# A change to a kernel

A Trainium2 kernel in raw Bass. Each change is traced through the code before it is run; then its result is given, and at the end why.

## The inputs

From the reference program:

~~~python
D_MODEL = 1024
BATCH = 1
SEQ = 1024
DEPTH = 1
CHUNK = 64
MIX_WIDTH = D_MODEL
CONV_WIDTH = MIX_WIDTH // 2
CONV_KERNEL = 31
HGRN_WIDTH = MIX_WIDTH - CONV_WIDTH
HGRN_HEAD_DIM = 128
HGRN_HEADS = HGRN_WIDTH // HGRN_HEAD_DIM
IN_WIDTH = 2 * CONV_WIDTH + 4 * HGRN_WIDTH
D_FF = -(-8 * D_MODEL // (3 * 256)) * 256
N_MOD = 6
EPS = 1e-6
kernel_name = "hymba_conformer_hgrn2_adaln_block"
_drawn_inputs = setup_inputs
def setup_inputs(seed: int = 0) -> dict:
    key = jax.random.key(seed)
    ks = jax.random.split(key, 20)
    nrm = lambda k, shape, s: jax.random.normal(k, shape, jnp.float32) * s
    gain = lambda k, shape: 1.0 + nrm(k, shape, 0.05)
    return {
        "x": nrm(ks[0], (BATCH, SEQ, D_MODEL), 1.0),
        "c": nrm(ks[1], (BATCH, D_MODEL), 1.0),
        "w_ada": nrm(ks[2], (DEPTH, D_MODEL, N_MOD * D_MODEL), D_MODEL ** -0.5),
        "b_ada": nrm(ks[3], (DEPTH, N_MOD * D_MODEL), 0.02),
        "g_pre_mix": gain(ks[4], (DEPTH, D_MODEL)),
        "g_post_mix": gain(ks[5], (DEPTH, D_MODEL)),
        "w_in": nrm(ks[6], (DEPTH, D_MODEL, IN_WIDTH), D_MODEL ** -0.5),
        "conv_w": nrm(ks[7], (DEPTH, CONV_KERNEL, CONV_WIDTH), CONV_KERNEL ** -0.5),
        "conv_b": nrm(ks[8], (DEPTH, CONV_WIDTH), 0.02),
        "conv_ln_g": gain(ks[9], (DEPTH, CONV_WIDTH)),
        "conv_ln_b": nrm(ks[10], (DEPTH, CONV_WIDTH), 0.02),
        "hgrn_lower_bounds": nrm(ks[11], (DEPTH, HGRN_WIDTH), 0.1),
        "hgrn_norm_g": gain(ks[12], (DEPTH, HGRN_HEAD_DIM)),
        "w_out": nrm(ks[13], (DEPTH, MIX_WIDTH, D_MODEL), MIX_WIDTH ** -0.5),
        "g_pre_ffn": gain(ks[14], (DEPTH, D_MODEL)),
        "g_post_ffn": gain(ks[15], (DEPTH, D_MODEL)),
        "w_ffn_in": nrm(ks[16], (DEPTH, D_MODEL, 2 * D_FF), D_MODEL ** -0.5),
        "w_ffn_out": nrm(ks[17], (DEPTH, D_FF, D_MODEL), D_FF ** -0.5),
    }
def setup_inputs(seed=0):
    import zlib
    import numpy as np
    out = dict(_drawn_inputs(seed))
    spreads = {}
    factors = {'conv_b': 6.503, 'conv_ln_g': 2.985, 'conv_ln_b': 8.0, 'hgrn_norm_g': 3.073}
    for name, (base, spread) in spreads.items():
        noise = np.random.default_rng([zlib.crc32(name.encode()), seed]).standard_normal(out[name].shape)
        drawn = base * np.exp(spread * noise) if base else spread * noise
        out[name] = __import__('jax').numpy.asarray(drawn.astype(out[name].dtype))
    for name, factor in factors.items():
        out[name] = (out[name] * factor).astype(out[name].dtype)
    return out
~~~

## The kernel

This version passes the check below. Parts that the changes do not touch are left out, as marked.

~~~python
from contextlib import ExitStack
import concourse.bass as bass
from concourse import mybir
F32 = mybir.dt.float32
F32R = mybir.dt.float32r
BF16 = mybir.dt.bfloat16
I32 = mybir.dt.int32
ALU = mybir.AluOpType
ACT = mybir.ActivationFunctionType
AX_X = mybir.AxisListType.X
ds = bass.ds
P = 128
D = 1024
S = 1024
KT = D // P
TT = S // P
HALF = 512
CHUNK = 64
TAPS = 31
HEADS = 4
CT = 4
FFT = 22
FB = FFT // 2
D_FF = FFT * P
EPS = 1e-6
HALVES = [1, 2, 4, 8, 16, 32, 64]
RAW = 2
WS = 3
N_IN = 6 * 4
N_OUT = KT
N_FFN = 3 * FFT
N_CHUNKS = N_IN + N_OUT + N_FFN
ROW_C, ROW_GPRE1, ROW_GPOST1, ROW_GPRE2, ROW_GPOST2 = 0, 8, 16, 24, 32
ROW_BADA, ROW_CB, ROW_LNG, ROW_LNB, ROW_LB, ROW_NG, ROWS = 40, 88, 92, 96, 100, 104, 105
CONV_KINDS = (("gate", 4), ("val", 0), ("i", 16), ("f", 12), ("q", 8))
CHUNKS = [(kind, t, base + t) for t in range(4) for kind, base in CONV_KINDS] + [("og", t, 20 + t) for t in range(4)]
SLOTS = ["VT", "VT", "M", "DIAG", "DIAG"] + ["S"] * 7 + ["KDT", "KDT", "C", "C", "O", "O", "OT", "OT"]
ACT_SLOTS = ("VT", "KDT", "O", "OT")
PLACES = [0, 1, 2, 4, 5, 7, 10, 13, 16, 19, 22, 25, 27, 28, 30, 31, 33, 34, 38, 39]
PLACES_LAST = [0, 0, 1, 3, 4, 6, 8, 9, 11, 13, 14, 16, 18, 19, 20, 21, 24, 25, 30, 31]
U_AT = 16
ADA_OPS = [(), (), (0, 1), (2, 3, 4), (5, 6, 7)]
TAPS_BEHIND = [0] * 17 + [1] * 9 + [2, 2, 2, 2, 2, 2, 2, 2, 3, 3, 3, 2, 2, 2]
TAPS_LEFT = [3, 3, 2, 2] + [1] * 12
TAPS_LEFT_LAST = [2] * 10 + [1, 1]
VEC_LOADS = 12
CREDIT = 1
LN_DVE = 3 * CT
class Tally:
    def __init__(self, eng, sem):
        self.eng, self.sem, self.n = eng, sem, 0
    def done(self, instruction):
        instruction.then_inc(self.sem, 1)
        self.n += 1
    def wait(self, behind=0):
        self.eng.wait_ge(self.sem, self.n - behind)
# ... lines 57 to 61 left out
def slot_count(kinds, n):
    return sum(SLOTS[m] in kinds for m in range(n))
A_HEAD = slot_count(ACT_SLOTS, len(SLOTS))
D_HEAD = len(SLOTS) - A_HEAD
def build(nc, t_in, out):
    x_d = t_in["x"].rearrange("a (i p) d -> (a p) i d", p=P)
    out_d = out.rearrange("a (i p) d -> (a p) i d", p=P)
    w_ada_d = t_in["w_ada"].rearrange("l (kt p) n -> (l p) kt n", p=P)
# ... lines 70 to 74 left out
    with ctx:
        def sem(name):
            return ctx.enter_context(nc.semaphore(name))
        def group(specs):
            made = []
            with ExitStack() as place:
                for name, shape, dt in specs:
                    made.append(place.enter_context(nc.sbuf_tensor(name, shape, dt)))
            return made
        def keep(name, shape, dt=F32):
            return ctx.enter_context(nc.sbuf_tensor(name, shape, dt))
        ident = keep("ident", [P, P])
        ones = keep("ones", [P, P])
        masks = keep("masks", [P, len(HALVES), P // 2])
        rows_a = keep("rows_a", [ROWS, P])
        rows_b = keep("rows_b", [TAPS * CT, P])
        vec = keep("vec", [P, ROWS])
        conv_w_col = keep("conv_w_col", [P, TAPS * CT])
        mod = keep("mod", [P, 48])
        cond = keep("cond", [P, KT])
        gs = keep("gs", [P, 2, KT])
        gg = keep("gg", [P, 2, KT])
        lb_tmp = keep("lb_tmp", [P, 4, HEADS])
        one_less_lb = keep("one_less_lb", [P, HEADS])
        ss = keep("ss", [P, 4, TT])
        rs = keep("rs", [P, 4, TT])
        ggb = keep("ggb", [P, D])
        raw = keep("raw", [P, RAW, D])
        w_hi = keep("w_hi", [P, WS, D], F32R)
        w_lo = keep("w_lo", [P, WS, D], F32R)
        ada0, = group([("ada0", [P, KT, 2 * D], F32)])
        ha_hi = keep("ha_hi", [P, 4, S], F32R)
        ha_lo = keep("ha_lo", [P, 4, S], F32R)
        hb_hi = keep("hb_hi", [P, 4, S], F32R)
        hb_lo = keep("hb_lo", [P, 4, S], F32R)
        x0, acc0, full0 = group([("x0", [P, TT, D], F32), ("acc0", [P, 2 * D], F32), ("full0", [P, 2, HALF], F32)])
        qk, f, tt, vt, v, pmat, kdt, state, on, ot, y4, og, ada, acc, sg, u = group([
            ("qk", [P, 2, S], F32), ("f", [P, S], F32), ("tt", [P, S], F32), ("vt", [P, S], F32),
            ("v", [P, TT, P], F32), ("pmat", [P, TT, P], F32), ("kdt", [P, TT, P], F32), ("state", [P, TT, P], F32),
# ... lines 114 to 125 left out
        pair = [ctx.enter_context(nc.psum_tensor(f"pair{i}", [P, S], F32)) for i in range(4)]
        def bank(i):
            return pair[i // 2][:, (i % 2) * HALF:(i % 2 + 1) * HALF]
        consts_ready = sem("consts_ready")
        vec_loaded = sem("vec_loaded")
        vec_turned = sem("vec_turned")
        vec_ready = sem("vec_ready")
        cond_ready = sem("cond_ready")
        x_loaded = [sem(f"x_loaded{i}") for i in range(4)]
        x1_loaded = [sem(f"x1_loaded{i}") for i in range(4)]
        ada0_loaded = [sem(f"ada0_loaded{i}") for i in range(KT)]
        ada0_used = sem("ada0_used")
        mod0_summed = sem("mod0_summed")
        mod_ready = sem("mod_ready")
        ss_ready = sem("ss_ready")
        xs_ready = sem("xs_ready")
        turned = sem("turned")
        full_ready = sem("full_ready")
        full_act = sem("full_act")
        hi_ready = sem("hi_ready")
        h_ready = sem("h_ready")
        raw_loaded = [sem(f"raw_loaded{i}") for i in range(RAW)]
        w_split = sem("w_split")
        w_used = sem("w_used")
# ... lines 150 to 197 left out
        def slot_bank(n):
            return bank(6 + n % 2)
        def chunk_freed(g):
            kind, t, _ = CHUNKS[g]
            if kind == "val":
                return u_evac, t + 1
            return chunk_evac, sum(k != "val" for k, _, _ in CHUNKS[:g + 1])
# ... lines 205 to 213 left out
        OUT_K = [4, 5, 6, 0, 1, 2, 3, 7]
        def turn_group(g):
            return g % KT, g // KT
        def out_pair(i):
            return pair[i + 2 if i < 2 else i % 2]
        def modulated(call, g):
            return full_act if g % 2 else full_ready, 8 * call + g // 2 + 1
        passed = sem("passed")
        loop_hi = sem("loop_hi")
        def apart(eng, *waits):
            for s_, n in waits:
                eng.wait_ge(s_, n)
            eng.sem_inc(passed, 1)
        block = ctx.enter_context(nc.Block())
        @block.sync
        def _(sp):
            a = lambda t, n: t.rearrange("l (r c) -> (l r) c", c=P)
            for row, name, n in ((ROW_C, "c", 8), (ROW_GPRE1, "g_pre_mix", 8), (ROW_GPOST1, "g_post_mix", 8),
                                 (ROW_GPRE2, "g_pre_ffn", 8), (ROW_GPOST2, "g_post_ffn", 8),
                                 (ROW_BADA, "b_ada", 48), (ROW_CB, "conv_b", 4), (ROW_LNG, "conv_ln_g", 4),
                                 (ROW_LNB, "conv_ln_b", 4), (ROW_LB, "hgrn_lower_bounds", 4),
                                 (ROW_NG, "hgrn_norm_g", 1)):
                sp.dma_start(rows_a[row:row + n, :], a(t_in[name], n)).then_inc(vec_loaded, 16)
            sp.dma_start(rows_b[:, :], t_in["conv_w"].rearrange("l j (t c) -> (l j t) c", c=P)).then_inc(vec_loaded, 16)
            for kt in range(2, KT):
                sp.dma_start(ada0[:, kt, :], w_ada_d[:, kt, 0:2 * D]).then_inc(ada0_loaded[kt], 16)
            for i in range(4):
                sp.dma_start(x0[:, 2 * i:2 * i + 2, :], x_d[:, 2 * i:2 * i + 2, :]).then_inc(x_loaded[i], 16)
            def load(g, src, ready):
                if ready is not None:
                    apart(sp, (w_split, ready))
                sp.dma_start(raw[:, g % RAW, :] if src.shape[1] != KT else
                             raw[:, g % RAW, :].rearrange("p (kt c) -> p kt c", kt=KT), src
                             ).then_inc(raw_loaded[g % RAW], 16)
            def load_chunk(g):
                ready = g - 1 if g >= RAW else None
                if g < N_IN:
                    base = CHUNKS[g][2]
                    load(g, w_in_d[:, :, base * P:(base + 1) * P], ready)
                else:
                    n = g - N_IN
                    load(g, w_out_d[:, OUT_K[n]:OUT_K[n] + 1, :], ready)
            def load_ada(n):
                if n >= 32:
                    return
                if n >= 2:
                    if (n - 2) % KT == 0:
                        sp.wait_ge(ada_product, n - 1)
                    else:
                        sp.wait_ge(ada_added, added(n - 2))
                t, j = divmod(n, KT)
                sp.dma_start(ada[:, n % 2, :], w_ada_d[:, j, (t + 2) * D:(t + 3) * D]).then_inc(ada_loaded[n % 2], 16)
            for g in range(RAW):
                load_chunk(g)
            load_ada(0)
            load_ada(1)
            for g in range(RAW, 4):
                load_chunk(g)
            for g in range(N_IN):
                if g + 4 < N_IN + WS:
                    load_chunk(g + 4)
# ... lines 275 to 296 left out
            for i in range(TT):
                if i < TT - 1:
                    sp.wait_ge(tail_done, TT + i + 1)
                else:
                    sp.wait_ge(last_done, 1)
                sp.dma_start(out_d[:, i, :], x1[:, i, :]).then_inc(out_stored, 16)
            sp.wait_ge(out_stored, 16 * TT)
        @block.gpsimd
        def _(pool):
            me = Tally(pool, pool_self)
            me.done(pool.memset(ident[:, :], 0.0))
            pool.memset(ones[:, :], 1.0).then_inc(consts_ready, 1)
            me.done(pool.memset(masks[:, :, :], 1.0))
            me.wait()
            pool.affine_select(out=ident[:, :], in_=ident[:, :], compare_op=ALU.not_equal, fill=1.0, base=0,
                               pattern=[[-1, P]], channel_multiplier=1).then_inc(consts_ready, 1)
            for n, half in enumerate(HALVES):
                blocks = P // (2 * half)
                m = masks[:, n, :].rearrange("s (b c) -> s b c", c=half)
                me.done(pool.affine_select(out=m, in_=m, compare_op=ALU.is_ge, fill=0.0, base=0,
                                           pattern=[[-2 * half, blocks], [0, half]], channel_multiplier=1))
                me.wait()
                me.done(pool.affine_select(out=m, in_=m, compare_op=ALU.is_ge, fill=0.0, base=half - 1,
                                           pattern=[[2 * half, blocks], [0, half]], channel_multiplier=-1))
            me.wait()
            pool.sem_inc(consts_ready, 1)
            def split(j, loads, free, to=None, after_ring=False):
                apart(pool, (raw_loaded[j % RAW], loads), *([(w_used, free)] if free is not None else []),
                      *([(ring_free, 1)] if after_ring else []))
                hi, lo = to if to is not None else (w_hi[:, j % WS, :], w_lo[:, j % WS, :])
                src = raw[:, j % RAW, :]
                me.done(pool.tensor_copy(hi, src))
                me.wait()
                pool.tensor_tensor(lo, src, hi, ALU.subtract).then_inc(w_split, 1)
            def low(g):
# ... lines 332 to 334 left out
            def split_at(g):
                split(g, 16 * (g // RAW + 1), None if g < WS else g - WS + 1)
            def add_ada(n):
                pool.wait_ge(ada_product, n + 1)
                if n % KT > 1:
                    pool.wait_ge(ada_added, added(n) - 1)
                pool.tensor_tensor(acc[:, :], acc[:, :], ada[:, n % 2, :], ALU.add).then_inc(ada_added, 1)
            def mix_head(t):
                pool.wait_ge(act_slots, A_HEAD * (t + 1))
                pool.wait_ge(*chunk_freed(20 + t))
                pool.tensor_tensor(ot[:, t, :], ot[:, t, :], og[:, :], ALU.mult).then_inc(mix_ready, 1)
            for g in range(WS):
                split_at(g)
            pool.wait_ge(h_ready, 16)
            pool.memset(pmat[:, :, :], 0.0).then_inc(p_clear, 1)
            for g in range(N_IN):
                if g > 20:
# ... lines 352 to 393 left out
        def _(act):
            me = Tally(act, act_self)
            def root_mean_square(src, junk, col, which, count):
                me.done(act.activation(junk, src, ACT.Square, accum_out=ss[:, which, col:col + 1]))
                me.wait()
                return act.activation(rs[:, which, col:col + 1], ss[:, which, col:col + 1], ACT.Sqrt,
                                      scale=1.0 / count, bias=EPS)
            for kt in range(2):
                act.dma_start(ada0[:, kt, :], w_ada_d[:, kt, 0:2 * D]).then_inc(ada0_loaded[kt], 16)
            act.wait_ge(vec_ready, 2)
            act.activation(cond[:, :], vec[:, ROW_C:ROW_C + KT], ACT.Silu).then_inc(cond_ready, 1)
            act.activation(lb_tmp[:, 1, :], lb_tmp[:, 0, :], ACT.Exp).then_inc(cond_ready, 1)
            def hi_parts(call, full, groups):
                for g in groups:
                    kt, half = turn_group(g)
                    if g % 2:
                        act.wait_ge(turned, 16 * call + g + 1)
                        if g > 1:
                            act.wait_ge(h_ready, 16 * call + g - 1)
                        act.activation(full[:, 1, :], bank(4 * call + g % 4), ACT.Identity, scale=gs[:, call, kt:kt + 1],
                                       bias=mod[:, 24 * call + kt:24 * call + kt + 1]).then_inc(full_act, 1)
                    act.wait_ge(*modulated(call, g))
                    dst = (ha_hi if kt < 4 else hb_hi)[:, kt % 4, half * HALF:(half + 1) * HALF]
                    act.activation(dst, full[:, g % 2, :], ACT.Copy).then_inc(hi_ready, 1)
            for i in range(TT):
                act.wait_ge(x_loaded[i // 2], 16)
                root_mean_square(x0[:, i, :], pair[2][:, :], i, 0, D).then_inc(ss_ready, 1)
            hi_parts(0, full0, range(16))
            act.wait_ge(vec_ready, 3)
            def high(g):
                act.wait_ge(raw_loaded[g % RAW], 16 * (g // RAW + 1))
                act.wait_ge(w_used, g - WS + 1)
                act.activation(w_hi[:, g % WS, :], raw[:, g % RAW, :], ACT.Copy).then_inc(hi_done, 1)
            def evacuate(g):
                kind, t, _ = CHUNKS[g]
                src = pair[g % 2][:, :]
                if kind == "val":
                    return
                act.wait_ge(w_used, g + 1)
                if kind == "gate":
                    if t:
                        act.wait_ge(u_evac, t)
                    act.activation(sg[:, :], src, ACT.Sigmoid).then_inc(chunk_evac, 1)
                elif kind == "i":
                    if t:
                        act.wait_ge(*slot_done(t - 1, 1))
                    act.activation(vt[:, :], src, ACT.Copy).then_inc(chunk_evac, 1)
                elif kind == "f":
                    if t:
                        act.wait_ge(*slot_done(t - 1, 13))
                        act.wait_ge(level, 8 * t)
                    me.done(act.activation(f[:, :], src, ACT.Sigmoid))
                    act.activation(qk[:, 1, :], src, ACT.Sigmoid, scale=-1.0).then_inc(chunk_evac, 1)
                    me.wait()
                    act.activation(f[:, :], f[:, :], ACT.Identity, scale=one_less_lb[:, t:t + 1],
                                   bias=lb_tmp[:, 2, t:t + 1]).then_inc(fk_ready, 1)
                    act.wait_ge(*chunk_freed(g))
                    act.activation(qk[:, 1, :], qk[:, 1, :], ACT.Copy, scale=one_less_lb[:, t:t + 1]
                                   ).then_inc(fk_ready, 1)
                elif kind == "q":
                    if t:
                        act.wait_ge(*slot_done(t - 1, 17))
                    act.activation(qk[:, 0, :], src, ACT.Silu).then_inc(chunk_evac, 1)
                else:
                    if t:
                        act.wait_ge(mix_ready, t)
                    act.activation(og[:, :], src, ACT.Silu).then_inc(chunk_evac, 1)
# ... lines 461 to 504 left out
            def ln_step(piece):
# ... lines 506 to 511 left out
                if piece == 28:
                    act.wait_ge(ln_pe, 2)
                    act.activation(ln_rs[:, :], pair[2][:, :], ACT.Ln, scale=1.0 / (CT * P), bias=EPS).then_inc(ln_act, 1)
                    act.wait_ge(ln_act, CT + 1)
                    act.activation(ln_rs[:, :], ln_rs[:, :], ACT.Exp, scale=-0.5).then_inc(ln_act, 1)
            act.wait_ge(h_ready, 16)
            for period in range(5):
                for piece in range(40 if period < 4 else 32):
                    c, k = divmod(piece, KT)
                    g = 5 * period + c
                    if k == 0:
                        if g:
                            evacuate(g - 1)
                        if WS <= g + 2 < N_IN:
                            high(g + 2)
                    if period and piece == (U_AT if period < 4 else 12):
# ... lines 528 to 593 left out
        def _(dve):
            me = Tally(dve, dve_self)
            dve.sem_inc(y_added, CREDIT)
            dve.wait_ge(vec_turned, 1)
            dve.tensor_copy(vec[:, :], pair[3][:, 0:ROWS]).then_inc(vec_ready, 1)
            me.done(dve.tensor_copy(conv_w_col[:, :], pair[3][:, P:P + TAPS * CT]))
            dve.wait_ge(vec_ready, 1)
            lbv = vec[:, ROW_LB:ROW_LB + HEADS]
            dve.tensor_tensor(lb_tmp[:, 0, :], lbv, lbv, ALU.subtract).then_inc(vec_ready, 1)
            dve.wait_ge(cond_ready, 2)
            me.done(dve.reciprocal(lb_tmp[:, 2, :], lb_tmp[:, 1, :]))
            me.wait()
            me.done(dve.tensor_tensor(lb_tmp[:, 3, :], lb_tmp[:, 1, :], lb_tmp[:, 2, :], ALU.mult))
            me.wait()
            me.done(dve.tensor_tensor(lb_tmp[:, 2, :], lb_tmp[:, 3, :], lb_tmp[:, 3, :], ALU.subtract))
            me.wait()
            dve.tensor_scalar(one_less_lb[:, :], lb_tmp[:, 2, :], -1.0, 1.0, ALU.mult, ALU.add).then_inc(vec_ready, 1)
            def normalise(dst, src, col, which):
                me.done(dve.reciprocal(rs[:, which, col:col + 1], rs[:, which, col:col + 1]))
                me.wait()
                return dve.tensor_scalar(dst, src, rs[:, which, col:col + 1], None, ALU.mult)
            for kt in range(KT):
                dve.wait_ge(ada0_loaded[kt], 16)
                if kt == 0:
                    dve.wait_ge(cond_ready, 1)
                    i_ = dve.tensor_scalar(acc0[:, :], ada0[:, 0, :], cond[:, 0:1], None, ALU.mult)
                else:
                    dve.wait_ge(ada0_used, kt)
                    i_ = dve.scalar_tensor_tensor(out=acc0[:, :], in0=ada0[:, kt, :], scalar=cond[:, kt:kt + 1],
                                                  in1=acc0[:, :], op0=ALU.mult, op1=ALU.add)
                i_.then_inc(ada0_used, 1)
            for i in range(TT):
                dve.wait_ge(ss_ready, i + 1)
                normalise(x0[:, i, :], x0[:, i, :], i, 0).then_inc(xs_ready, 1)
            dve.wait_ge(mod0_summed, 1)
            me.done(dve.tensor_tensor(mod[:, 0:16], pair[3][:, 256:272], vec[:, ROW_BADA:ROW_BADA + 16], ALU.add))
            me.wait()
            dve.scalar_tensor_tensor(out=gs[:, 0, :], in0=mod[:, 8:16], scalar=1.0,
                                     in1=vec[:, ROW_GPRE1:ROW_GPRE1 + KT], op0=ALU.add, op1=ALU.mult).then_inc(mod_ready, 1)
            dve.wait_ge(mod_ready, 1)
            def modulate(call, full, groups):
                def lo(g):
                    kt, half = turn_group(g)
                    dve.wait_ge(hi_ready, 16 * call + g + 1)
                    cols = slice(half * HALF, (half + 1) * HALF)
                    hi = (ha_hi if kt < 4 else hb_hi)[:, kt % 4, cols]
                    dve.tensor_tensor((ha_lo if kt < 4 else hb_lo)[:, kt % 4, cols], full[:, g % 2, :], hi,
                                      ALU.subtract).then_inc(h_ready, 1)
                for g in groups:
                    kt, half = turn_group(g)
                    if g % 2 == 0:
                        dve.wait_ge(turned, 16 * call + g + 1)
                        if g >= 2:
                            dve.wait_ge(h_ready, 16 * call + g - 1)
                        dve.tensor_scalar(full[:, 0, :], bank(4 * call + g % 4), gs[:, call, kt:kt + 1],
                                          mod[:, 24 * call + kt:24 * call + kt + 1], ALU.mult, ALU.add
                                          ).then_inc(full_ready, 1)
                    if g > groups[0]:
                        lo(g - 1)
                lo(groups[-1])
            modulate(0, full0, range(16))
            dve.wait_ge(h_ready, 16)
            me.done(dve.memset(u[:, 0:TAPS - 1], 0.0))
            me.wait()
            dve.wait_ge(consts_ready, 3)
            dve.wait_ge(p_clear, 1)
            def gated(t):
                dve.wait_ge(*chunk_freed(5 * t))
                dve.wait_ge(w_used, 5 * t + 2)
                if t:
                    dve.wait_ge(tap_done, 2 * TAPS * t)
                dve.tensor_tensor(u[:, TAPS - 1:], sg[:, :], pair[(5 * t + 1) % 2][:, :], ALU.mult).then_inc(u_evac, 1)
# ... lines 666 to 680 left out
            def taps(period, piece):
                behind = sum(TAPS_BEHIND)
                if period < 4 and piece > U_AT:
                    base, table, at = 2 * TAPS * period, TAPS_BEHIND, piece
                else:
                    table = TAPS_LEFT if period < 4 else TAPS_LEFT_LAST
                    if period == 0 or piece >= len(table):
                        return
                    base, at = 2 * TAPS * (period - 1) + behind, piece
                for n in range(base + sum(table[:at]), base + sum(table[:at + 1])):
                    tap(n)
# ... lines 692 to 755 left out
            def add_square(t):
                dve.wait_ge(ln_act, t + 1)
                if t > 1:
                    dve.wait_ge(ln_added, CT + t - 2)
                dve.tensor_tensor(ln_f[:, 1, :], ln_sq[:, 0, :] if t == 1 else ln_f[:, 1, :], ln_sq[:, t % 2, :], ALU.add
                                  ).then_inc(ln_added, 1)
# ... lines 762 to 772 left out
                if 22 <= piece < 25:
                    add_square(piece - 21)
            for period in range(5):
                for piece in range(40 if period < 4 else 32):
                    if period < 4 and piece == U_AT:
                        gated(period)
                    taps(period, piece)
# ... lines 780 to 882 left out
            me.done(dve.reciprocal(rs[:, 1, i:i + 1], rs[:, 1, i:i + 1]))
            me.wait()
            dve.scalar_tensor_tensor(out=x1[:, i, :], in0=tail_tmp[:, i % 2, :], scalar=rs[:, 1, i:i + 1],
                                     in1=x1[:, i, :], op0=ALU.mult, op1=ALU.add).then_inc(last_done, 1)
        @block.tensor
        def _(pe):
            pe.wait_ge(consts_ready, 2)
            pe.wait_ge(vec_loaded, 16 * VEC_LOADS)
            pe.transpose(pair[3][:, 0:ROWS], rows_a[:, :], ident[0:ROWS, 0:ROWS])
            pe.transpose(pair[3][:, P:P + TAPS * CT], rows_b[:, :], ident[0:TAPS * CT, 0:TAPS * CT]).then_inc(vec_turned, 1)
            def column_sums(src, dst, tiles):
                for n in range(tiles):
                    i_ = pe.matmul(dst[:, n:n + 1], src[:, n * P:(n + 1) * P], ones[:, 0:1], start=True, stop=True)
                return i_
            pe.wait_ge(ada0_used, KT)
            pe.wait_ge(vec_ready, 2)
            column_sums(acc0, pair[3][:, 256:272], 16).then_inc(mod0_summed, 1)
            def turn_tiles(call, src, groups):
                for g in groups:
                    kt, half = turn_group(g)
                    if g >= 4:
                        pe.wait_ge(*modulated(call, g - 4))
                    for i in range(4):
                        tile = 4 * half + i
                        pe.wait_ge(xs_ready, TT * call + tile + 1)
                        i_ = pe.transpose(bank(4 * call + g % 4)[:, i * P:(i + 1) * P],
                                          src[:, tile % src.shape[1], kt * P:(kt + 1) * P], ident[:, :])
                    i_.then_inc(turned, 1)
            turn_tiles(0, x0, range(16))
            def split_product(dst, slot, w_cols, x_hi, x_lo, first, last):
                wh, wl = w_hi[:, slot, w_cols], w_lo[:, slot, w_cols]
                steps = [(wh, x_hi), (wh, x_lo), (wl, x_hi)]
                for s_, (w, x) in enumerate(steps):
                    for half in range(2):
                        cols = slice(half * HALF, (half + 1) * HALF)
                        i_ = pe.matmul(dst[:, cols], w, x[:, cols], start=first and s_ == 0, stop=last and s_ == 2)
                return i_
# ... lines 920 to 971 left out
            def channel_sums(dst, src):
                for half in range(2):
                    cols = slice(half * HALF, (half + 1) * HALF)
                    i_ = pe.matmul(dst[:, cols], ones[:, :], src[:, cols], start=True, stop=True)
                i_.then_inc(ln_pe, 1)
            def ln_step(piece):
                if piece == 16:
                    pe.wait_ge(ln_added, CT - 1)
                    channel_sums(pair[2], ln_f[:, 0, :])
                if piece == 26:
                    pe.wait_ge(ln_added, 2 * (CT - 1))
                    pe.wait_ge(ln_dve, CT)
                    channel_sums(pair[2], ln_f[:, 1, :])
            pe.wait_ge(h_ready, 16)
            for period in range(5):
                for piece in range(40 if period < 4 else 32):
                    c, kt = divmod(piece, KT)
                    g = 5 * period + c
                    if kt == 0:
                        pe.wait_ge(w_split, g + 1)
                        if g >= 2:
                            pe.wait_ge(*chunk_freed(g - 2))
# ... lines 994 to 1024 left out
                    i_ = token_product(out_pair(i), hi[:, kt % 4, tokens], lo[:, kt % 4, tokens], wh, wl,
                                       n == 0, n == N_OUT - 1)
                return i_
            pe.wait_ge(mod_ready, 4)
            pe.wait_ge(*bank_freed(3, 19))
            gg_rows(0, pair[3])
            pe.wait_ge(*chunk_freed(N_IN - 2))
            out_tile(2, range(WS))
            pe.wait_ge(*chunk_freed(N_IN - 1))
            out_tile(3, range(WS))
            pe.wait_ge(ln_act, CT + 1)
            out_tile(0, range(WS))
            pe.wait_ge(ggb_ready, 1)
# ... lines 1038 to 1103 left out
_SHAPES = [("x", (1, S, D)), ("c", (1, D)), ("w_ada", (1, D, 6 * D)), ("b_ada", (1, 6 * D)), ("g_pre_mix", (1, D)),
# ... lines 1105 to 1108 left out
def kernel(**inputs):
# ... lines 1110 to 1113 left out
    arrays, t_in = {}, {}
    for name, shape in _SHAPES:
# ... lines 1116 to 1118 left out
        t_in[name] = nc.dram_tensor(f"in_{name}", a.shape, mybir.dt.from_np(a.dtype), kind="ExternalInput").ap()
    out = nc.dram_tensor("out", (1, S, D), F32, kind="ExternalOutput").ap()
# ... lines 1121 to 1124 left out
~~~

## The check

Each version is built for the chip and then run in the instruction-level simulator with its race detector on. The run must end, and the outputs must be finite and agree with the reference within bounds. A version can fail by a data race, a semaphore race, a deadlock, NaN or inf, wrong values, a read of memory that it has not written, or a refusal by the build. The simulator fills memory that was never written with NaN and refuses most reads of bytes that still belong to an earlier tile.

## Change 1, to the kernel above

~~~diff
--- before.py
+++ after.py
@@ -43,7 +43,7 @@
 TAPS_BEHIND = [0] * 17 + [1] * 9 + [2, 2, 2, 2, 2, 2, 2, 2, 3, 3, 3, 2, 2, 2]
 TAPS_LEFT = [3, 3, 2, 2] + [1] * 12
 TAPS_LEFT_LAST = [2] * 10 + [1, 1]
-VEC_LOADS = 12
+VEC_LOADS = 11
 CREDIT = 1
 LN_DVE = 3 * CT
 class Tally:
@@ -99,15 +99,17 @@
         ss = keep("ss", [P, 4, TT])
         rs = keep("rs", [P, 4, TT])
         ggb = keep("ggb", [P, D])
+        full0 = ggb[:, :].rearrange("p (s n) -> p s n", s=2)
+        acc0 = keep("acc0", [P, 2, 2, 2 * P])
+        scale_bias = keep("scale_bias", [P, KT])
         raw = keep("raw", [P, RAW, D])
         w_hi = keep("w_hi", [P, WS, D], F32R)
         w_lo = keep("w_lo", [P, WS, D], F32R)
-        ada0, = group([("ada0", [P, KT, 2 * D], F32)])
         ha_hi = keep("ha_hi", [P, 4, S], F32R)
         ha_lo = keep("ha_lo", [P, 4, S], F32R)
         hb_hi = keep("hb_hi", [P, 4, S], F32R)
         hb_lo = keep("hb_lo", [P, 4, S], F32R)
-        x0, acc0, full0 = group([("x0", [P, TT, D], F32), ("acc0", [P, 2 * D], F32), ("full0", [P, 2, HALF], F32)])
+        x0, ada0 = group([("x0", [P, TT, D], F32), ("ada0", [P, KT, KT, 2, P], F32)])
         qk, f, tt, vt, v, pmat, kdt, state, on, ot, y4, og, ada, acc, sg, u = group([
             ("qk", [P, 2, S], F32), ("f", [P, S], F32), ("tt", [P, S], F32), ("vt", [P, S], F32),
             ("v", [P, TT, P], F32), ("pmat", [P, TT, P], F32), ("kdt", [P, TT, P], F32), ("state", [P, TT, P], F32),
@@ -127,6 +129,8 @@
         def bank(i):
             return pair[i // 2][:, (i % 2) * HALF:(i % 2 + 1) * HALF]
         consts_ready = sem("consts_ready")
+        c_loaded = sem("c_loaded")
+        c_turned = sem("c_turned")
         vec_loaded = sem("vec_loaded")
         vec_turned = sem("vec_turned")
         vec_ready = sem("vec_ready")
@@ -134,7 +138,9 @@
         x_loaded = [sem(f"x_loaded{i}") for i in range(4)]
         x1_loaded = [sem(f"x1_loaded{i}") for i in range(4)]
         ada0_loaded = [sem(f"ada0_loaded{i}") for i in range(KT)]
-        ada0_used = sem("ada0_used")
+        acc_ready = sem("acc_ready")
+        full0_ready = sem("full0_ready")
+        mod0_ready = sem("mod0_ready")
         mod0_summed = sem("mod0_summed")
         mod_ready = sem("mod_ready")
         ss_ready = sem("ss_ready")
@@ -217,7 +223,9 @@
         def out_pair(i):
             return pair[i + 2 if i < 2 else i % 2]
         def modulated(call, g):
-            return full_act if g % 2 else full_ready, 8 * call + g // 2 + 1
+            return full_act if g % 2 else full_ready, 8 * (call - 1) + g // 2 + 1
+        def group_bank(g):
+            return bank(4 + g % 4)
         passed = sem("passed")
         loop_hi = sem("loop_hi")
         def apart(eng, *waits):
@@ -227,18 +235,6 @@
         block = ctx.enter_context(nc.Block())
         @block.sync
         def _(sp):
-            a = lambda t, n: t.rearrange("l (r c) -> (l r) c", c=P)
-            for row, name, n in ((ROW_C, "c", 8), (ROW_GPRE1, "g_pre_mix", 8), (ROW_GPOST1, "g_post_mix", 8),
-                                 (ROW_GPRE2, "g_pre_ffn", 8), (ROW_GPOST2, "g_post_ffn", 8),
-                                 (ROW_BADA, "b_ada", 48), (ROW_CB, "conv_b", 4), (ROW_LNG, "conv_ln_g", 4),
-                                 (ROW_LNB, "conv_ln_b", 4), (ROW_LB, "hgrn_lower_bounds", 4),
-                                 (ROW_NG, "hgrn_norm_g", 1)):
-                sp.dma_start(rows_a[row:row + n, :], a(t_in[name], n)).then_inc(vec_loaded, 16)
-            sp.dma_start(rows_b[:, :], t_in["conv_w"].rearrange("l j (t c) -> (l j t) c", c=P)).then_inc(vec_loaded, 16)
-            for kt in range(2, KT):
-                sp.dma_start(ada0[:, kt, :], w_ada_d[:, kt, 0:2 * D]).then_inc(ada0_loaded[kt], 16)
-            for i in range(4):
-                sp.dma_start(x0[:, 2 * i:2 * i + 2, :], x_d[:, 2 * i:2 * i + 2, :]).then_inc(x_loaded[i], 16)
             def load(g, src, ready):
                 if ready is not None:
                     apart(sp, (w_split, ready))
@@ -265,10 +261,17 @@
                 sp.dma_start(ada[:, n % 2, :], w_ada_d[:, j, (t + 2) * D:(t + 3) * D]).then_inc(ada_loaded[n % 2], 16)
             for g in range(RAW):
                 load_chunk(g)
+            for i in range(4):
+                sp.dma_start(x0[:, 2 * i:2 * i + 2, :], x_d[:, 2 * i:2 * i + 2, :]).then_inc(x_loaded[i], 16)
+            columns = w_ada_d[:, :, 0:2 * D].rearrange("p j (s n) -> p j s n", s=2)
+            for kt in range(KT):
+                for s_ in range(2):
+                    sp.dma_start(ada0[:, kt, :, s_, :], columns[:, :, s_, kt * P:(kt + 1) * P]).then_inc(ada0_loaded[kt], 16)
+            for g in range(RAW, 4):
+                load_chunk(g)
+            sp.wait_ge(h_ready, 16)
             load_ada(0)
             load_ada(1)
-            for g in range(RAW, 4):
-                load_chunk(g)
             for g in range(N_IN):
                 if g + 4 < N_IN + WS:
                     load_chunk(g + 4)
@@ -306,20 +309,9 @@
             me = Tally(pool, pool_self)
             me.done(pool.memset(ident[:, :], 0.0))
             pool.memset(ones[:, :], 1.0).then_inc(consts_ready, 1)
-            me.done(pool.memset(masks[:, :, :], 1.0))
             me.wait()
             pool.affine_select(out=ident[:, :], in_=ident[:, :], compare_op=ALU.not_equal, fill=1.0, base=0,
                                pattern=[[-1, P]], channel_multiplier=1).then_inc(consts_ready, 1)
-            for n, half in enumerate(HALVES):
-                blocks = P // (2 * half)
-                m = masks[:, n, :].rearrange("s (b c) -> s b c", c=half)
-                me.done(pool.affine_select(out=m, in_=m, compare_op=ALU.is_ge, fill=0.0, base=0,
-                                           pattern=[[-2 * half, blocks], [0, half]], channel_multiplier=1))
-                me.wait()
-                me.done(pool.affine_select(out=m, in_=m, compare_op=ALU.is_ge, fill=0.0, base=half - 1,
-                                           pattern=[[2 * half, blocks], [0, half]], channel_multiplier=-1))
-            me.wait()
-            pool.sem_inc(consts_ready, 1)
             def split(j, loads, free, to=None, after_ring=False):
                 apart(pool, (raw_loaded[j % RAW], loads), *([(w_used, free)] if free is not None else []),
                       *([(ring_free, 1)] if after_ring else []))
@@ -343,8 +335,21 @@
                 pool.wait_ge(act_slots, A_HEAD * (t + 1))
                 pool.wait_ge(*chunk_freed(20 + t))
                 pool.tensor_tensor(ot[:, t, :], ot[:, t, :], og[:, :], ALU.mult).then_inc(mix_ready, 1)
-            for g in range(WS):
+            for g in range(2):
                 split_at(g)
+            me.done(pool.memset(masks[:, :, :], 1.0))
+            me.wait()
+            for n, half in enumerate(HALVES):
+                blocks = P // (2 * half)
+                m = masks[:, n, :].rearrange("s (b c) -> s b c", c=half)
+                me.done(pool.affine_select(out=m, in_=m, compare_op=ALU.is_ge, fill=0.0, base=0,
+                                           pattern=[[-2 * half, blocks], [0, half]], channel_multiplier=1))
+                me.wait()
+                me.done(pool.affine_select(out=m, in_=m, compare_op=ALU.is_ge, fill=0.0, base=half - 1,
+                                           pattern=[[2 * half, blocks], [0, half]], channel_multiplier=-1))
+            me.wait()
+            pool.sem_inc(consts_ready, 1)
+            split_at(2)
             pool.wait_ge(h_ready, 16)
             pool.memset(pmat[:, :, :], 0.0).then_inc(p_clear, 1)
             for g in range(N_IN):
@@ -398,11 +403,17 @@
                 me.wait()
                 return act.activation(rs[:, which, col:col + 1], ss[:, which, col:col + 1], ACT.Sqrt,
                                       scale=1.0 / count, bias=EPS)
-            for kt in range(2):
-                act.dma_start(ada0[:, kt, :], w_ada_d[:, kt, 0:2 * D]).then_inc(ada0_loaded[kt], 16)
-            act.wait_ge(vec_ready, 2)
-            act.activation(cond[:, :], vec[:, ROW_C:ROW_C + KT], ACT.Silu).then_inc(cond_ready, 1)
-            act.activation(lb_tmp[:, 1, :], lb_tmp[:, 0, :], ACT.Exp).then_inc(cond_ready, 1)
+            a = lambda t, n: t.rearrange("l (r c) -> (l r) c", c=P)
+            act.dma_start(rows_a[ROW_C:ROW_C + KT, :], a(t_in["c"], KT)).then_inc(c_loaded, 16)
+            for row, name, n in ((ROW_BADA, "b_ada", 48), (ROW_GPRE1, "g_pre_mix", 8), (ROW_GPOST1, "g_post_mix", 8),
+                                 (ROW_GPRE2, "g_pre_ffn", 8), (ROW_GPOST2, "g_post_ffn", 8),
+                                 (ROW_CB, "conv_b", 4), (ROW_LNG, "conv_ln_g", 4),
+                                 (ROW_LNB, "conv_ln_b", 4), (ROW_LB, "hgrn_lower_bounds", 4),
+                                 (ROW_NG, "hgrn_norm_g", 1)):
+                act.dma_start(rows_a[row:row + n, :], a(t_in[name], n)).then_inc(vec_loaded, 16)
+            act.dma_start(rows_b[:, :], t_in["conv_w"].rearrange("l j (t c) -> (l j t) c", c=P)).then_inc(vec_loaded, 16)
+            act.wait_ge(c_turned, 1)
+            act.activation(cond[:, :], pair[3][:, 256:256 + KT], ACT.Silu).then_inc(cond_ready, 1)
             def hi_parts(call, full, groups):
                 for g in groups:
                     kt, half = turn_group(g)
@@ -418,7 +429,20 @@
             for i in range(TT):
                 act.wait_ge(x_loaded[i // 2], 16)
                 root_mean_square(x0[:, i, :], pair[2][:, :], i, 0, D).then_inc(ss_ready, 1)
-            hi_parts(0, full0, range(16))
+            for kt in range(KT):
+                for half in range(2):
+                    g = 2 * kt + half
+                    act.wait_ge(turned, g + 1)
+                    if g >= 2:
+                        act.wait_ge(h_ready, g - 1)
+                    act.activation(full0[:, half, :], group_bank(g), ACT.Identity, scale=gs[:, 0, kt:kt + 1],
+                                   bias=mod[:, kt:kt + 1]).then_inc(full0_ready, 1)
+                for half in range(2):
+                    act.wait_ge(full0_ready, 2 * kt + half + 1)
+                    dst = (ha_hi if kt < 4 else hb_hi)[:, kt % 4, half * HALF:(half + 1) * HALF]
+                    act.activation(dst, full0[:, half, :], ACT.Copy).then_inc(hi_ready, 1)
+            act.wait_ge(vec_ready, 2)
+            act.activation(lb_tmp[:, 1, :], lb_tmp[:, 0, :], ACT.Exp).then_inc(cond_ready, 1)
             act.wait_ge(vec_ready, 3)
             def high(g):
                 act.wait_ge(raw_loaded[g % RAW], 16 * (g // RAW + 1))
@@ -515,13 +539,14 @@
                     act.wait_ge(ln_act, CT + 1)
                     act.activation(ln_rs[:, :], ln_rs[:, :], ACT.Exp, scale=-0.5).then_inc(ln_act, 1)
             act.wait_ge(h_ready, 16)
+            evacuate(0)
+            high(WS)
             for period in range(5):
-                for piece in range(40 if period < 4 else 32):
+                for piece in range(0 if period else 16, 40 if period < 4 else 32):
                     c, k = divmod(piece, KT)
                     g = 5 * period + c
                     if k == 0:
-                        if g:
-                            evacuate(g - 1)
+                        evacuate(g - 1)
                         if WS <= g + 2 < N_IN:
                             high(g + 2)
                     if period and piece == (U_AT if period < 4 else 12):
@@ -600,37 +625,70 @@
             dve.wait_ge(vec_ready, 1)
             lbv = vec[:, ROW_LB:ROW_LB + HEADS]
             dve.tensor_tensor(lb_tmp[:, 0, :], lbv, lbv, ALU.subtract).then_inc(vec_ready, 1)
-            dve.wait_ge(cond_ready, 2)
-            me.done(dve.reciprocal(lb_tmp[:, 2, :], lb_tmp[:, 1, :]))
-            me.wait()
-            me.done(dve.tensor_tensor(lb_tmp[:, 3, :], lb_tmp[:, 1, :], lb_tmp[:, 2, :], ALU.mult))
-            me.wait()
-            me.done(dve.tensor_tensor(lb_tmp[:, 2, :], lb_tmp[:, 3, :], lb_tmp[:, 3, :], ALU.subtract))
-            me.wait()
-            dve.tensor_scalar(one_less_lb[:, :], lb_tmp[:, 2, :], -1.0, 1.0, ALU.mult, ALU.add).then_inc(vec_ready, 1)
+            me.done(dve.tensor_scalar(scale_bias[:, :], vec[:, ROW_BADA + KT:ROW_BADA + 2 * KT], 1.0, None, ALU.add))
+            def lower_bounds():
+                dve.wait_ge(cond_ready, 2)
+                me.done(dve.reciprocal(lb_tmp[:, 2, :], lb_tmp[:, 1, :]))
+                me.wait()
+                me.done(dve.tensor_tensor(lb_tmp[:, 3, :], lb_tmp[:, 1, :], lb_tmp[:, 2, :], ALU.mult))
+                me.wait()
+                me.done(dve.tensor_tensor(lb_tmp[:, 2, :], lb_tmp[:, 3, :], lb_tmp[:, 3, :], ALU.subtract))
+                me.wait()
+                dve.tensor_scalar(one_less_lb[:, :], lb_tmp[:, 2, :], -1.0, 1.0, ALU.mult, ALU.add).then_inc(vec_ready, 1)
             def normalise(dst, src, col, which):
                 me.done(dve.reciprocal(rs[:, which, col:col + 1], rs[:, which, col:col + 1]))
                 me.wait()
                 return dve.tensor_scalar(dst, src, rs[:, which, col:col + 1], None, ALU.mult)
-            for kt in range(KT):
-                dve.wait_ge(ada0_loaded[kt], 16)
-                if kt == 0:
-                    dve.wait_ge(cond_ready, 1)
-                    i_ = dve.tensor_scalar(acc0[:, :], ada0[:, 0, :], cond[:, 0:1], None, ALU.mult)
-                else:
-                    dve.wait_ge(ada0_used, kt)
-                    i_ = dve.scalar_tensor_tensor(out=acc0[:, :], in0=ada0[:, kt, :], scalar=cond[:, kt:kt + 1],
-                                                  in1=acc0[:, :], op0=ALU.mult, op1=ALU.add)
-                i_.then_inc(ada0_used, 1)
+            def sum_rows(kt, rows):
+                for j in rows:
+                    src = ada0[:, kt, j, :, :].rearrange("p s n -> p (s n)")
+                    dst = acc0[:, kt % 2, j % 2, :]
+                    if j == 0:
+                        dve.wait_ge(ada0_loaded[kt], 32)
+                    if j < 2:
+                        i_ = dve.tensor_scalar(dst, src, cond[:, j:j + 1], None, ALU.mult)
+                    else:
+                        me.wait(behind=1)
+                        i_ = dve.scalar_tensor_tensor(out=dst, in0=src, scalar=cond[:, j:j + 1], in1=dst,
+                                                      op0=ALU.mult, op1=ALU.add)
+                    me.done(i_)
+                if rows[-1] == KT - 1:
+                    me.wait()
+                    dve.sem_inc(acc_ready, 1)
+            def scale_shift(kt):
+                dve.wait_ge(mod0_summed, kt + 1)
+                sums = group_bank(2 * kt)
+                dve.scalar_tensor_tensor(out=gs[:, 0, kt:kt + 1], in0=sums[:, 1:2], scalar=scale_bias[:, kt:kt + 1],
+                                         in1=vec[:, ROW_GPRE1 + kt:ROW_GPRE1 + kt + 1], op0=ALU.add, op1=ALU.mult)
+                dve.tensor_tensor(mod[:, kt:kt + 1], sums[:, 0:1], vec[:, ROW_BADA + kt:ROW_BADA + kt + 1], ALU.add
+                                  ).then_inc(mod0_ready, 1)
+            def low_half(g):
+                kt, half = divmod(g, 2)
+                dve.wait_ge(hi_ready, g + 1)
+                cols = slice(half * HALF, (half + 1) * HALF)
+                hi, lo = (ha_hi, ha_lo) if kt < 4 else (hb_hi, hb_lo)
+                dve.tensor_tensor(lo[:, kt % 4, cols], full0[:, half, :], hi[:, kt % 4, cols], ALU.subtract
+                                  ).then_inc(h_ready, 1)
             for i in range(TT):
                 dve.wait_ge(ss_ready, i + 1)
                 normalise(x0[:, i, :], x0[:, i, :], i, 0).then_inc(xs_ready, 1)
-            dve.wait_ge(mod0_summed, 1)
-            me.done(dve.tensor_tensor(mod[:, 0:16], pair[3][:, 256:272], vec[:, ROW_BADA:ROW_BADA + 16], ALU.add))
-            me.wait()
-            dve.scalar_tensor_tensor(out=gs[:, 0, :], in0=mod[:, 8:16], scalar=1.0,
-                                     in1=vec[:, ROW_GPRE1:ROW_GPRE1 + KT], op0=ALU.add, op1=ALU.mult).then_inc(mod_ready, 1)
-            dve.wait_ge(mod_ready, 1)
+            dve.wait_ge(cond_ready, 1)
+            sum_rows(0, range(KT))
+            for kt in range(KT):
+                if kt < KT - 1:
+                    sum_rows(kt + 1, range(2))
+                scale_shift(kt)
+                if kt:
+                    low_half(2 * kt - 2)
+                if kt < KT - 1:
+                    sum_rows(kt + 1, range(2, 5))
+                if kt:
+                    low_half(2 * kt - 1)
+                if kt < KT - 1:
+                    sum_rows(kt + 1, range(5, KT))
+            low_half(2 * KT - 2)
+            low_half(2 * KT - 1)
+            lower_bounds()
             def modulate(call, full, groups):
                 def lo(g):
                     kt, half = turn_group(g)
@@ -651,7 +709,6 @@
                     if g > groups[0]:
                         lo(g - 1)
                 lo(groups[-1])
-            modulate(0, full0, range(16))
             dve.wait_ge(h_ready, 16)
             me.done(dve.memset(u[:, 0:TAPS - 1], 0.0))
             me.wait()
@@ -773,7 +830,7 @@
                 if 22 <= piece < 25:
                     add_square(piece - 21)
             for period in range(5):
-                for piece in range(40 if period < 4 else 32):
+                for piece in range(0 if period else 16, 40 if period < 4 else 32):
                     if period < 4 and piece == U_AT:
                         gated(period)
                     taps(period, piece)
@@ -887,6 +944,8 @@
         @block.tensor
         def _(pe):
             pe.wait_ge(consts_ready, 2)
+            pe.wait_ge(c_loaded, 16)
+            pe.transpose(pair[3][:, 256:256 + KT], rows_a[0:KT, :], ident[0:KT, 0:KT]).then_inc(c_turned, 1)
             pe.wait_ge(vec_loaded, 16 * VEC_LOADS)
             pe.transpose(pair[3][:, 0:ROWS], rows_a[:, :], ident[0:ROWS, 0:ROWS])
             pe.transpose(pair[3][:, P:P + TAPS * CT], rows_b[:, :], ident[0:TAPS * CT, 0:TAPS * CT]).then_inc(vec_turned, 1)
@@ -894,9 +953,6 @@
                 for n in range(tiles):
                     i_ = pe.matmul(dst[:, n:n + 1], src[:, n * P:(n + 1) * P], ones[:, 0:1], start=True, stop=True)
                 return i_
-            pe.wait_ge(ada0_used, KT)
-            pe.wait_ge(vec_ready, 2)
-            column_sums(acc0, pair[3][:, 256:272], 16).then_inc(mod0_summed, 1)
             def turn_tiles(call, src, groups):
                 for g in groups:
                     kt, half = turn_group(g)
@@ -908,7 +964,31 @@
                         i_ = pe.transpose(bank(4 * call + g % 4)[:, i * P:(i + 1) * P],
                                           src[:, tile % src.shape[1], kt * P:(kt + 1) * P], ident[:, :])
                     i_.then_inc(turned, 1)
-            turn_tiles(0, x0, range(16))
+            def mod_sums(kt):
+                pe.wait_ge(acc_ready, kt + 1)
+                if kt >= 2:
+                    pe.wait_ge(full0_ready, 2 * kt - 3)
+                for s_ in range(2):
+                    for part in range(2):
+                        i_ = pe.matmul(group_bank(2 * kt)[:, s_:s_ + 1], acc0[:, kt % 2, part, s_ * P:(s_ + 1) * P],
+                                       ones[:, 0:1], start=part == 0, stop=part == 1)
+                i_.then_inc(mod0_summed, 1)
+            def turn_x(kt):
+                pe.wait_ge(mod0_ready, kt + 1)
+                for half in range(2):
+                    g = 2 * kt + half
+                    if g >= 4:
+                        pe.wait_ge(full0_ready, g - 3)
+                    for i in range(4):
+                        pe.wait_ge(xs_ready, 4 * half + i + 1)
+                        i_ = pe.transpose(group_bank(g)[:, i * P:(i + 1) * P],
+                                          x0[:, 4 * half + i, kt * P:(kt + 1) * P], ident[:, :])
+                    i_.then_inc(turned, 1)
+            pe.wait_ge(cond_ready, 1)
+            pe.wait_ge(vec_ready, 2)
+            for kt in range(2):
+                mod_sums(kt)
+                turn_x(kt)
             def split_product(dst, slot, w_cols, x_hi, x_lo, first, last):
                 wh, wl = w_hi[:, slot, w_cols], w_lo[:, slot, w_cols]
                 steps = [(wh, x_hi), (wh, x_lo), (wl, x_hi)]
@@ -982,9 +1062,22 @@
                     pe.wait_ge(ln_added, 2 * (CT - 1))
                     pe.wait_ge(ln_dve, CT)
                     channel_sums(pair[2], ln_f[:, 1, :])
-            pe.wait_ge(h_ready, 16)
+            pe.wait_ge(w_split, 2)
+            for kt in range(KT):
+                pe.wait_ge(h_ready, 2 * kt + 2)
+                hi, lo = (ha_hi, ha_lo) if kt < 4 else (hb_hi, hb_lo)
+                for g in range(2):
+                    i_ = split_product(pair[g], g, slice(kt * P, (kt + 1) * P), hi[:, kt % 4, :], lo[:, kt % 4, :],
+                                       kt == 0, kt == KT - 1)
+                    if kt == KT - 1:
+                        i_.then_inc(w_used, 1)
+                    elif kt < KT - 2:
+                        if g == 0:
+                            mod_sums(kt + 2)
+                        else:
+                            turn_x(kt + 2)
             for period in range(5):
-                for piece in range(40 if period < 4 else 32):
+                for piece in range(0 if period else 16, 40 if period < 4 else 32):
                     c, kt = divmod(piece, KT)
                     g = 5 * period + c
                     if kt == 0:
~~~

### Trace

1. Hunks, in order.
- `VEC_LOADS` 12 to 11.
- `full0` becomes a view of `ggb`. `acc0` becomes a kept [P,2,2,256]. `scale_bias` is new. `ada0` becomes [P,8,8,2,128] and moves from under `ha_*`/`hb_*` into the group with `x0`.
- New semaphores `c_loaded`, `c_turned`, `acc_ready`, `full0_ready`, `mod0_ready`; `ada0_used` goes. `modulated` uses `call - 1`. `group_bank(g)` is bank 4..7.
- sync: the row loads leave; `x0` and 16 `ada0` loads follow chunks 0 and 1; `load_ada` now waits for `h_ready` 16.
- gpsimd: masks are built between `split_at(1)` and `split_at(2)`.
- scalar: takes the row loads, `cond` from PSUM, and a per-`kt` Identity/Copy; `Exp` comes later; `evacuate(0)` and `high(WS)` come ahead of the period loop.
- vector: `sum_rows`, `scale_shift`, `low_half`; `lower_bounds` later; the `mod_ready` increment and `modulate(0, ...)` go.
- tensor: `c` is turned first; `mod_sums` and `turn_x` are interleaved with chunks 0 and 1. The scalar, vector and tensor loops start period 0 at piece 16.

2. Space. Kept tensors up to `hb_lo`: small ones 5,444 bytes, `ggb` 4,096, `acc0` 4,096, `scale_bias` 32, `raw` 8,192, `w_hi` and `w_lo` 24,576, `ha`/`hb` 65,536; sum 111,972. The group adds 32,768 + 65,536 = 98,304, giving 210,276. The Trainium skill's SBUF page gives about 208 KiB usable, 212,992 bytes. It fits with about 2,500 bytes left, enough for 32-byte rounding.

3. Loads. `vec_loaded` gets ten row loads plus `rows_b`: 11, equal to the constant. Row `c` has its own wait, `pe.wait_ge(c_loaded, 16)`, before the full `rows_a` transpose. Each `ada0_loaded[kt]` receives two loads, and the wait is for the full 32. Source and destination are both [128,8,128].

4. Does the overlay of `ada0` and `x0` get overwritten early? `ada` loads follow `sp.wait_ge(h_ready, 16)`; `pmat`, `u` and `sg` writes follow the same count. Count 16 needs every transpose of `x0` and comes after the last `sum_rows`. The overlay is closed. `ggb` is also free: the last `full0` reads are those `low_half` subtractions, and out-projection work comes later.

5. `sum_rows`, kt=0: j=0 and j=1 write parts 0 and 1; j=2 has `me.wait(behind=1)`, so j=0 is complete; likewise up to j=7. A final `me.wait()` precedes `dve.sem_inc(acc_ready, 1)`. Slot reuse: `sum_rows(2, range(2))` writes slot 0 after `scale_shift(0)` waited for `mod0_summed` 1. For kt=7, slot 1 was released by `mod0_summed` 6. Both operands start at partition 0.

6. `mod_sums`: column 0 accumulates parts 0 and 1, then column 1 does. The second `start` clears bits but not column 0's finished data, as the PSUM page says. `scale_shift` gives (scale + 1 + b) * g; `scale_bias` precedes a `me.wait()`. Only one tensor input comes from PSUM. The `gs` write carries no increment, but the following `mod` write on the in-order vector queue does, and scalar reads only after `mod0_ready` and `turned`.

7. Banks 4..7. The `Square` junk in `pair[2]` ends before `xs_ready` 8, hence before `acc_ready` 1. For kt=2, `mod_sums` needs `full0_ready` 1, so group 0 has left bank 4. `turn_x(2)` needs 1 and 2; kt=7 needs 11 and 12 for groups 10 and 11. `turn_x(kt)` also waits for the vector read through `mod0_ready`. Reuse is closed.

8. Bank 6 at the start. `cond` is read by scalar from `pair[3][:, 256:264]` after `c_turned`. The next tensor instructions write columns 0:105 and 128:252 of bank 6 after `vec_loaded` only. `pe.wait_ge(cond_ready, 1)` stands after them. Bytes are disjoint, so no value is lost by address, yet no line orders a scalar read and a tensor write in one bank. The PSUM page warns that overlap in time raises a collision. In time, `c` is the first load on the queue and eleven loads follow; `cond` is an eight-column read. The vector copy of `vec` in the same bank is likewise not ordered with it. This stays an exposed place, harmful only on overlap or if the detector counts whole banks without regard to time.

9. Cycle check. Tensor does `mod_sums(0)`, `turn_x(0)`, `mod_sums(1)`, `turn_x(1)`, then needs `h_ready` 2. Vector pass kt=1 does `scale_shift(1)`, `low_half(0)`, `low_half(1)`, needing only `mod0_summed` 2 and `hi_ready` 2. It then finishes `sum_rows(2)`, so tensor kt=0 can run `mod_sums(2)`. Vector kt=2 waits for `mod0_summed` 3, which comes after `h_ready` 2. At kt=7 the last low halves give 15 and 16. `w_split` 2 comes before the masks; chunk 2 needs `w_split` 1 and chunk 3 needs 2. Scalar `Exp` follows `vec_ready` 2, and `lower_bounds` then reaches `vec_ready` 3. No cycle.

10. `full0[:, half]` is rewritten for g after `h_ready` g-1, which covers group g-2, the same half. The `hi` copy waits for `full0_ready`. `turned`, `hi_ready` and `h_ready` still end at 16, so call 1 bases stand; `full_ready` and `full_act` now start in call 1, matching `call - 1`.

11. Chunks 0 and 1 accumulate in banks 0..3 and give `w_used` 1 and 2. `high(3)` waits for 1 and `high(4)` for 2. Scalar at piece 16 does `evacuate(1)`, which returns for `val`. `gated(0)` at piece 16 is kept. `ADA_OPS` has nothing for the two skipped chunk places. Further per-piece lines are left out.

12. Removed increment of `mod_ready`. `pe.wait_ge(mod_ready, 4)` remains, and the lines adding the other counts are left out. If the passing total was exactly 4, this wait would hang; if it was 5, it would not. The printed lines do not settle it.

13. Weighing. Two places stay exposed: bank 6 during `cond` (step 8) and the count of `mod_ready` (step 12). Neither is shown to fail by printed lines: the first has disjoint bytes and a short early read, the second rests on unseen increments. All data paths, counts and bank reuse traced otherwise close. The riskiest new access otherwise is the `ada` load over `ada0`, closed by `sp.wait_ge(h_ready, 16)`. The forecast is a pass, held with little margin; a bank conflict or a hang at `mod_ready` would be the way it fails.

Verdict before the run: it passes the check (chance of passing: 52 in 100).

### Result

The version failed with a data race.

~~~text
PsumBankConflict: PSUM bank conflict (core 0): PE WRITE(pair3) and the earlier Activation READ(pair3) both use PSUM bank 6, partitions 0-31, and nothing orders them: the earlier instruction is Activation instruction #13 and engine PE is only synchronized with Activation instructions through #0.
Prior Instruction I-704 : ACT Activation wait:S[c_turned]>=1 out=[dt.float32@cond_set:[[8, 128], [1, 8]]] in=[dt.float32@pair3_set+256:[[1024, 128], [1, 8]], 0, 1, 0] func=ActivationFunctionType.Silu  update:S[cond_ready]++1
Current Instruction I-2862 :  PE Matmult wait:S[vec_loaded]>=176 out=[dt.float32@pair3_set:[[1024, 128], [1, 105]]] in=[dt.float32@ident_set:[[128, 105], [1, 105]], dt.float32@rows_a_set:[[128, 105], [1, 128]]] start_tensor_calc=True stop_tensor_calc=True is_transpose=True tile_size=(128, 128) tile_position=(0, 0) 
~~~

## Trying a fix

Step 8 found this: the PE transpose into `pair3`, held only by `vec_loaded` 176, is unordered with Activation's Silu read in bank 6. The wait for `cond_ready` 1 belongs ahead of it. Step 12's exposed count is closed too, by restoring the first `mod_ready` increment.

~~~diff
--- before.py
+++ after.py
@@ -689,4 +689,5 @@
             low_half(2 * KT - 2)
             low_half(2 * KT - 1)
+            dve.sem_inc(mod_ready, 1)
             lower_bounds()
             def modulate(call, full, groups):
@@ -947,4 +948,5 @@
             pe.wait_ge(c_loaded, 16)
             pe.transpose(pair[3][:, 256:256 + KT], rows_a[0:KT, :], ident[0:KT, 0:KT]).then_inc(c_turned, 1)
+            pe.wait_ge(cond_ready, 1)
             pe.wait_ge(vec_loaded, 16 * VEC_LOADS)
             pe.transpose(pair[3][:, 0:ROWS], rows_a[:, :], ident[0:ROWS, 0:ROWS])
@@ -985,5 +987,4 @@
                                           x0[:, 4 * half + i, kt * P:(kt + 1) * P], ident[:, :])
                     i_.then_inc(turned, 1)
-            pe.wait_ge(cond_ready, 1)
             pe.wait_ge(vec_ready, 2)
             for kt in range(2):
~~~

Silu completes before either wide transpose, and `vec_turned` carries that order to the vector copies. Silu needs only `c_turned`, issued before the new wait, so no cycle arises. The restored `mod_ready` increment gives every later wait the count it had in the passing kernel. The space total is unchanged. The remaining risk is a second conflict in the interleaved banks or in left-out lines that this early fault hid; the traced reuse makes a pass likely. Chance of passing: 82 in 100.

The patched version passed the check.

The run confirms the earlier wait for `cond_ready`; it was not run on a chip. The patch cures the conflict and carries the order on to the vector copies through `vec_turned`. It gives up the overlap of the Silu with the two row transposes. The `mod_ready` increment returns the count to the passing kernel's, but that it was needed is a guess at left-out lines: no run tested that hunk alone, so it is not proven.

## Why change 1 failed

The rule is in the PSUM page of the Trainium skill: two engines that use one bank and quadrant need an order between them, whatever the columns. `vec_loaded` is raised by DMAs alone, all issued ahead of the Silu, so a wait on it says nothing about that scalar read.

Before the change `cond` was computed from `vec` in SBUF, so the scalar engine did not read bank 6 at this point.

On a chip the accesses collide only if they coincide; eleven later loads make that unlikely, but no line prevents it. The PSUM page then gives an error and mostly wrong data for the reader. Harm is possible, not certain (not run).

The trace in hindsight. Step 8 found the exact pair and the missing order, then let it go: "harmful only on overlap or if the detector counts whole banks without regard to time". Step 13 repeated "disjoint bytes and a short early read", and its claim that neither place is shown to fail by printed lines is false for bank 6: the printed lines show both accesses and no order between them. Likely timing was taken for an order. The race detector asks whether anything orders the two accesses, not how far apart they are in time; the late `pe.wait_ge(cond_ready, 1)` showed that no guard existed.

Step 8's side remark is true: in the failing version `vec_turned` follows `c_turned` on the tensor queue, but nothing orders the vector copies with the scalar read. The PSUM page counts two readers on one bank and quadrant as a collision too. In the patched version `vec_turned` comes only after `cond_ready` 1, so the same wait orders these as well.

Step 12's doubt was fair: the change drops one `mod_ready` increment and keeps `pe.wait_ge(mod_ready, 4)`. The failing run ended before that wait could matter, and the patched version gives the increment back. Whether the wait would have hung without it no run shows. Since the change leaves the left-out lines alone, restoring the increment lets each of their waits meet the count that it met in the passing kernel.

To carry over. When a change adds a PSUM read or write on one engine, look for an order, direct or through waits on other engines, between it and each access of the same bank and quadrant by another engine; disjoint columns and a long DMA in between are no order. When an increment is removed, lower the later waits that counted it, or keep the increment.
